# A change to a kernel

A Trainium2 kernel in raw Bass. Each change is traced through the code before it is run; then its result is given, and at the end why.

## The inputs

From the reference program:

~~~python
D_MODEL = 1024
BATCH = 1
SEQ = 512
DEPTH = 1
DEC_BATCH = 8
DEC_SEQ = 1
PAST_LEN = 512
PAGE_SIZE = 128
H_DIFF = 4
DH_DIFF = 64
H_DSA = 8
DH_DSA = 64
H_IDX = 8
DH_IDX = 64
TOPK_MAX = 256
N_GROUPS = 4
EXPERTS_PER_GROUP = 8
N_EXPERTS = N_GROUPS * EXPERTS_PER_GROUP
D_EXPERT = 512
TOP_K_EXPERTS = 2
ROPE_THETA = 10000.0
EPS = 1e-6
Q_BLOCK = 128
DSA_Q_BLOCK = 64
W_DIFF = H_DIFF * 2 * DH_DIFF
W_DSA = H_DSA * DH_DSA
W_IDX_Q = H_IDX * DH_IDX
SPLIT_SIZES = (W_DIFF, W_DIFF, W_DIFF, W_DSA, W_DSA, W_DSA, W_IDX_Q, DH_IDX, H_IDX, D_MODEL, D_MODEL)
P_TOTAL = 3 * W_DIFF + 3 * W_DSA + W_IDX_Q + DH_IDX + H_IDX + 2 * D_MODEL
kernel_name = 'diffattn_dsa_hiermoe_step'
~~~

The reference program's inputs, by name, type and shape:

~~~text
x_prompt: float32 [1, 512, 1024]
x_sample: float32 [8, 1, 1024]
cache_diff_k: float32 [1, 40, 128, 4, 2, 64]
cache_diff_v: float32 [1, 40, 128, 4, 128]
cache_dsa_k: float32 [1, 40, 128, 8, 64]
cache_dsa_v: float32 [1, 40, 128, 8, 64]
cache_idx_k: float32 [1, 40, 128, 64]
page_table: int32 [8, 4]
g_mix: float32 [1, 1024]
w_in: float32 [1, 1024, 5704]
g_q_diff: float32 [1, 64]
g_k_diff: float32 [1, 64]
lam_q1: float32 [1, 64]
lam_k1: float32 [1, 64]
lam_q2: float32 [1, 64]
lam_k2: float32 [1, 64]
g_subln: float32 [1, 128]
g_q_dsa: float32 [1, 64]
g_k_dsa: float32 [1, 64]
w_o_diff: float32 [1, 512, 1024]
w_o_dsa: float32 [1, 512, 1024]
w_out: float32 [1, 1024, 1024]
g_ffn: float32 [1, 1024]
w_group: float32 [1, 1024, 4]
w_router: float32 [1, 1024, 32]
w_gate: float32 [1, 32, 1024, 512]
w_up: float32 [1, 32, 1024, 512]
w_down: float32 [1, 32, 512, 1024]
~~~

## The kernel

This version passes the check below. Parts that the changes do not touch are left out, as marked.

~~~python
import concourse.bass as bass
from concourse import mybir
from contextlib import ExitStack
import numpy as np
F32, I32 = mybir.dt.float32, mybir.dt.int32
ALU = mybir.AluOpType
ACT = mybir.ActivationFunctionType
AX = mybir.AxisListType
D = 1024
KD = D // 128
SEQ, NS = 512, 8
NT = SEQ // 128
TILES = NT + 1
TOK = SEQ + NS
ROWS = [128] * NT + [NS]
H, DH = 8, 64
W = H * DH
# ... lines 18 to 25 left out
NE = NG * EG
DE = 512
CAP = 64
NX = 2 * TOK // CAP
NBLK = NE + NX
# ... lines 31 to 66 left out
class Chain:
    def __init__(self, eng, sem):
        self.eng, self.sem, self.n = eng, sem, 0
    def __call__(self, ins):
        self.n += 1
        ins.then_inc(self.sem, 1)
        self.eng.wait_ge(self.sem, self.n)
def bcast(ap, n, axis):
    shape = list(ap.shape)
    return ap.unsqueeze(axis).to_broadcast(shape[:axis] + [n] + shape[axis:])
ORDER = ["qi", "kw", "ks", "qs", "vs", "kd", "qd", "vd"]
UNITS = [(k, i) for k in ORDER for i in range(TILES)]
# ... lines 79 to 116 left out
def project(nc, io, s):
    U = len(UNITS)
    with ExitStack() as ctx:
        sb = lambda n, sh, dt=F32: ctx.enter_context(nc.sbuf_tensor("p_" + n, sh, dt))
        ps = lambda n, sh: ctx.enter_context(nc.psum_tensor("p_" + n, sh, F32))
        sem = lambda n: s.next_sems.append(nc.alloc_semaphore("p_" + n)) or s.next_sems[-1]
        sq = sb("sq", [128, 2, W])
        ms, rs = sb("ms", [128, 2, H]), sb("rs", [128, 2, H])
# ... lines 125 to 144 left out
        (proj, z_free, squared, ms_ready, rs_ready, y_ready, turned, turn_out, pool_chain, chain, x_ready, x_free, relu_done, relu_used,
         wi_ready, ptab_in, pages_in, kTi_ready, ss_ready, samp, blk0, zs_ready, newk_ready, tb_ready) = map(sem, (
             "proj z_free squared ms_ready rs_ready y_ready turned turn_out pool_chain chain x_ready x_free relu_done "
             "relu_used wi_ready ptab_in pages_in kTi_ready ss_ready samp blk0 zs_ready newk_ready tb_ready").split())
        stored = [sem(f"stored{n}") for n in range(ROWS_KEPT)]
        lams_in, lam_sum, lam_exp, q_stored = map(sem, "lams_in lam_sum lam_exp q_stored".split())
        consts_in, more_in, x_sq, scales, x_scaled, x_turned, evicted, gains_in, tables_made, more_consts = map(
            sem, "consts_in more_in x_sq scales x_scaled x_turned evicted gains_in tables_made more_consts".split())
        x_in = [sem(f"x_in{n}") for n in range(3)]
        x_arrived = [(x_in[0], 16), (x_in[1], 16)] + [(x_in[2], 32)] * (TILES - 2)
        msx, rsx = sb("msx", [128, TILES]), sb("rsx", [128, TILES])
        xn = s.T["kd"][:].rearrange("p j t -> p (j t)").rearrange("p (a d) -> p a d", a=2)
        junk = sq[:].rearrange("p a w -> p (a w)")
        x_bank = [tp, xs, tp, xs, xs]
# ... lines 159 to 165 stand in the diff
        extras = {prompt_units[n // 2]: IDX_STEPS[n:n + 2] for n in range(0, len(IDX_STEPS), 2)}
        y_of = {}
        slot_stores = [0] * ROWS_KEPT
# ... lines 169 to 180 left out
        def take_rows(i):
            p = ROWS[i]
            nc.vector.wait_ge(more_in, 16)
            for h in range(2):
                nc.vector.wait_ge(x_turned, 2 * i + h + 1)
                nc.vector.tensor_tensor(s.xT[:, 4 * h:4 * h + 4, 128 * i:128 * i + p],
                                        x_bank[i][h][:].rearrange("p (j t) -> p j t", j=4)[:, :, 0:p],
                                        bcast(s.gmix[:, 4 * h:4 * h + 4], p, 2), ALU.mult).then_inc(evicted, 1)
# ... lines 189 to 200 left out
        def fold_gains(g):
            nc.vector.wait_ge(gains_in, 80)
            for e in range(2):
                nc.vector.tensor_tensor(s.rg[:, g, e], s.rope[:, e], bcast(s.gains[:, g, :], TILES, 1), ALU.mult).then_inc(tables_made, 1)
# ... lines 205 to 209 left out
        def _(sp):
            sp.dma_start(s.x[:, 0, :], io["x_prompt"][0, 0:128, :]).then_inc(x_in[0], 16)
            sp.dma_start(s.c[:, C_MH:C_END], io["consts"][:, C_MH:C_END]).then_inc(consts_in, 16)
            sp.dma_start(s.ident, io["consts"][:, C_ID:C_LT]).then_inc(consts_in, 16)
# ... lines 214 to 353 left out
        def _(act):
            ns = nt = nx = nz = 0
            for i, p in enumerate(ROWS):
                act.wait_ge(*x_arrived[i])
                if i:
                    act.wait_ge(x_sq, i)
# ... lines 360 to 423 left out
        def _(pool):
# ... lines 425 to 433 left out
            for u, (k, i) in enumerate(UNITS):
                if k in NORMED:
# ... lines 436 to 447 left out
                    nc.gpsimd.tensor_tensor(tb[0:p, :].rearrange("p (h d) -> p h d", h=H), t0[0:p, :].rearrange("p (h d) -> p h d", h=H),
                                            bcast(s.rg[0:p, g, 1, i, :], H, 1), ALU.mult).then_inc(tb_ready, 1)
        @block.vector
        def _(dve):
# ... lines 452 to 459 left out
            def sums(u):
                nonlocal nm
                k, i = UNITS[u]
                if k in NORMED:
# ... lines 464 to 467 left out
                    nc.vector.tensor_reduce(ms[0:p, nm % 2, :], heads(sq[0:p, nm % 2, :]), AX.X, ALU.add).then_inc(ms_ready, 1)
                    nm += 1
            def finish(u):
# ... lines 471 to 495 left out
                else:
# ... lines 497 to 500 left out
                    nc.vector.tensor_tensor(heads(t0[0:p, :]), heads(bank[0:p, :]), bcast(rs[0:p, nr % 2, :], DH, 2), ALU.mult).then_inc(z_free, 1)
# ... lines 502 to 516 left out
                if k not in NORMED:
                    nc.vector.tensor_tensor(vb, src, bcast(sin, hh, 1), ALU.mult).then_inc(z_free, 1)
# ... lines 519 to 617 left out
def attend_prompt(nc, io, s):
    UN, JN = len(A_UNITS), len(JOBS)
    with ExitStack() as ctx:
        sb = lambda n, sh, dt=F32: ctx.enter_context(nc.sbuf_tensor("a_" + n, sh, dt))
        ps = lambda n, sh: ctx.enter_context(nc.psum_tensor("a_" + n, sh, F32))
        sem = lambda n: ctx.enter_context(nc.semaphore("a_" + n))
# ... lines 624 to 626 left out
        osq, on = sb("osq", [128, W]), sb("on", [128, W])
        oms, ors = sb("oms", [128, 4]), sb("ors", [128, 4])
        page, prods, qB, logit = s.key_page, s.key_prod, s.qB, s.logit
        S = [ps(f"S{n}", [128, W]) for n in range(2)]
        T = [ps(f"T{n}", [128, W]) for n in range(2)]
        O = [ps(f"O{n}", [128, W]) for n in range(2)]
        G = [ps(f"G{n}", [128, W]) for n in range(2)]
        (chain, scored, max_ready, p_ready, combined, turned, copied, pv_done, o_sq, o_ms, o_rs,
         pool_chain, o_ready, o_turned, o_done, gate_made, gate_out, k_used, k_summed, inv_ready, p_scaled, s_out) = map(sem, (
             "chain scored max_ready p_ready combined turned copied pv_done o_sq o_ms o_rs "
             "pool_chain o_ready o_turned o_done gate_made gate_out k_used k_summed inv_ready p_scaled s_out").split())
        O_d, O_s = O
        w_more = [sem(f"w_more{n}") for n in range(2)]
# ... lines 640 to 646 stand in the diff
        jobs_upto = lambda n: sum(j[3] <= n - LAG for j in JOBS)
        turns = []
        for q in range(JN):
            turns += [("job", q)] + [("out", t) for t in range(NT) if last_job[t, "d"] == q - OUT_LAG]
        bank_of = {use: T[x % 2] for x, use in enumerate(turns)}
        @block.sync
# ... lines 653 to 754 left out
        def _(act):
# ... lines 756 to 772 left out
            def gate(u):
# ... lines 774 to 777 left out
                nc.scalar.copy(logit[:, u % 3, :], G[u % 2][:, 0:HT]).then_inc(gate_out, 1)
# ... lines 779 to 806 left out
        def _(pool):
# ... lines 808 to 814 left out
            def inverse_rms(t):
# ... lines 816 to 818 left out
                nc.gpsimd.tensor_scalar(ors[:], oms[:], 1.0 / (2 * DH), EPS, ALU.mult, ALU.add).then_inc(pool_chain, 1)
                pool.wait_ge(pool_chain, t + 1)
# ... lines 821 to 827 left out
        def _(dve):
# ... lines 829 to 847 left out
            def output_scaled(t):
# ... lines 849 to 851 left out
                nc.vector.tensor_tensor(on[:].rearrange("p (h e) -> p h e", e=2 * DH), O_d[:].rearrange("p (h e) -> p h e", e=2 * DH),
                                        bcast(ors[:], 2 * DH, 2), ALU.mult).then_inc(o_ready, 1)
# ... lines 854 to 910 left out
OUT_TILES = [0, 1, NT, 2, 3]
HW = DE // 2
# ... lines 913 to 926 left out
def merge(nc, io, s):
    R = NS * H
    with ExitStack() as ctx:
        sb = lambda n, sh, dt=F32: ctx.enter_context(nc.sbuf_tensor("g_" + n, sh, dt))
        ps = lambda n, sh: ctx.enter_context(nc.psum_tensor("g_" + n, sh, F32))
        sem = lambda n: ctx.enter_context(nc.semaphore("g_" + n))
# ... lines 933 to 936 left out
        branch = sb("branch", [128, W])
# ... lines 938 to 946 left out
        od, oq, orr, orx = (sb(n, [128, NB * NS]) for n in ("od", "oq", "orr", "orx"))
        mh = sb("mh", [128, NB * NS])
# ... lines 949 to 957 stand in the diff
        small = scp[:, D:3 * 516]
        geq, gcand, pen, dgr, gexp = (small[:, 4 * n:4 * n + NG] for n in range(5))
        gm, gmin, dd, dl, gs, gden = (small[:, 24 + n:25 + n] for n in range(6))
        Lm, Lm2, C = (small[:, 40 + 32 * n:72 + 32 * n] for n in range(3))
        unfilled, early = small[0:CAP, 232:232 + NE], small[0:CAP, 264:264 + NE]
# ... lines 963 to 983 stand in the diff
        def _(sp):
            for m, (c, b, n) in enumerate(PAGES):
# ... lines 986 to 991 left out
            sp.dma_start(gT[:], io["g_ffn"][0].rearrange("(j p) -> p j", p=128), allow_slow_non_contiguous=True).then_inc(wr_in, 16)
            sp.dma_start(wr[:, :, 0:NG], io["w_group"][0].rearrange("(j p) c -> p j c", p=128)).then_inc(wr_in, 16)
            sp.dma_start(wr[:, :, NG:NG + NE], io["w_router"][0].rearrange("(j p) c -> p j c", p=128)).then_inc(wr_in, 16)
            sp.dma_start(s.gffn[:], io["g_ffn"][0].rearrange("(p j) -> p j", j=KD)).then_inc(wr_in, 16)
# ... lines 996 to 1001 left out
            sp.wait_ge(summed, 2 * TILES)
            load_expert(sp, io, s, 2, 1)
# ... lines 1004 to 1009 stand in the diff
            pool.dma_start(s.wo[1], io["w_o_dsa"][0].rearrange("(j p) c -> p j c", p=128)).then_inc(s.wo_in[1], 16)
            nc.gpsimd.memset(aZ[:], 0.0).then_inc(zeros_ready, 1)
# ... lines 1012 to 1016 left out
            pool.wait_ge(zeros_ready, 2)
            pool.wait_ge(orr_ready, 1)
            nc.gpsimd.tensor_tensor(orx[:], orr[:], mh[:], ALU.pow).then_inc(o_rs, 1)
# ... lines 1020 to 1025 stand in the diff
                nc.gpsimd.tensor_scalar(rs[0:p, i:i + 1], ms[0:p, i:i + 1], 1.0 / D, EPS, ALU.mult, ALU.add).then_inc(pool_chain, 1)
                pool.wait_ge(pool_chain, a + 1)
                nc.gpsimd.tensor_tensor(rs[0:p, i:i + 1], rs[0:p, i:i + 1], s.c[0:p, C_MH:C_MH + 1], ALU.pow).then_inc(rms, 1)
        @block.tensor
        def _(pe):
# ... lines 1031 to 1051 left out
            def summing(i, h, between=()):
                if i == NT:
                    pe.wait_ge(ms_ready, 1)
                if order(i) == 0:
                    pe.wait_ge(merged_ready, KD)
                    pe.wait_ge(w_out_in[h], 16)
                else:
                    pe.wait_ge(x_done, half(i, h) - 2)
# ... lines 1060 to 1068 left out
            def values(c, b):
# ... lines 1070 to 1072 left out
                if b == 0:
                    pe.wait_ge(a_ready, 1 + "ds".index(k))
                    if k == "s":
                        pe.wait_ge(ov_ready, 1)
                for n in range(NPAGE):
                    m = PAGES.index((c, b, n))
                    pe.wait_ge(page_in[m % PLACES], 16 * (m // PLACES + 1))
                    nc.tensor.matmul(acc[32 * n:32 * n + 32, :], aZ[:, n, b, :], page[:, m % PLACES, :], start=b % group == 0,
                                     stop=n > 0 and b % group == group - 1, skip_group_check=True).then_inc(v_used, 1)
                if b % group == group - 1:
                    nc.tensor.matmul(acc[0:32, :], aN[k][:, 32 * (b // group):32 * (b // group) + 32], s.row["v" + k], start=False,
                                     stop=True, skip_group_check=True).then_inc(o_ready, 1)
# ... lines 1085 to 1092 left out
            def norm(i, h):
# ... lines 1094 to 1096 left out
                else:
                    pe.wait_ge(hT_out, half(i, h) - 2)
                pe.wait_ge(x_done, half(i, h))
# ... lines 1100 to 1102 left out
                last.then_inc(h_turned, 1)
            def logit(i):
                a, p = order(i), ROWS[i]
                if a == 0:
                    pe.wait_ge(wr_ready, 1)
                else:
                    pe.wait_ge(tab_in, a)
                for j in range(KD):
                    if j % 4 == 0:
                        pe.wait_ge(hT_out, half(i, j // 4))
                    last = nc.tensor.matmul(ring[2][0:p, 64 * (a % 2):64 * (a % 2) + NG + NE], hT[:, a % 2, j, 0:p], wr[:, j, :],
                                            start=j == 0, stop=j == KD - 1, skip_group_check=True)
                last.then_inc(logits, 1)
            def rank(i):
                a, p = order(i), ROWS[i]
                pe.wait_ge(decided, a + 1)
# ... lines 1119 to 1122 left out
                last.then_inc(ranked, 1)
            def tables(i):
                a, p = order(i), ROWS[i]
                at = lambda k: Rk[0:p, k].rearrange("p h c -> p (h c)")
                if a < TILES - 1:
                    pe.wait_ge(shares_in, a + 1)
                    for k in range(2):
                        last = nc.tensor.matmul(TB, at(k), Wk[0:p, :, k, :], start=a == 0 and k == 0, stop=False, skip_group_check=True)
                    last.then_inc(tabled, 1)
                    return
                pe.wait_ge(tab_in, a + 1)
                for k in range(2):
                    last = nc.tensor.matmul(TBt, at(k), Wk[0:p, 0, k, :], start=False, stop=k == 1, skip_group_check=True)
# ... lines 1136 to 1142 stand in the diff
            m = 0
            for sl in range(SLOTS_A):
                v, vb = VALUES_AT.get(sl, ("", []))
# ... lines 1146 to 1151 left out
                if sl == 0:
                    pe.wait_ge(sel_read, 1)
                    pe.wait_ge(nk_ready, 1)
                    nc.tensor.matmul(O[0:R, 16:32], s.c[0:NS, C_E:C_ET], nk[:].rearrange("b c h -> b (c h)"), start=True, stop=True).then_inc(nk_up, 1)
# ... lines 1156 to 1213 left out
        def _(act):
# ... lines 1215 to 1217 left out
            def exp(m):
# ... lines 1219 to 1221 left out
                nc.scalar.activation(gate_s[:, NS * m:NS * m + NS], g[:, SEQ:TOK], ACT.Sigmoid).then_inc(gs_exp, 1)
                nc.scalar.activation(g[:, 0:SEQ], g[:, 0:SEQ], ACT.Sigmoid).then_inc(g_exp, 1)
            def copy_norm(i, h):
                a, p = order(i), ROWS[i]
                act.wait_ge(h_turned, half(i, h))
                if a >= 2:
                    act.wait_ge(logits, a - 1)
                nc.scalar.copy(hT[:, a % 2, 4 * h:4 * h + 4, 0:p], ring[h][:].rearrange("p (j q) -> p j q", j=4)[:, :, 0:p]).then_inc(hT_out, 1)
            def store_x(i):
                act.dma_start(io["y_p"][128 * i:128 * i + ROWS[i], :] if i < NT else io["y_s"], s.x[0:ROWS[i], i, :]).then_inc(s.x_stored, 16)
            def square(i):
                a, p = order(i), ROWS[i]
                act.wait_ge(x_done, half(i, 1))
                if a:
# ... lines 1236 to 1253 stand in the diff
                act.wait_ge(rms, a + 1)
                nc.scalar.activation(gexp[0:p, :], dgr[0:p, :], ACT.Exp, scale=rs[0:p, i:i + 1], accum_out=gs[0:p, :]).then_inc(weighed, 1)
                act.wait_ge(differ, 2 * a + 2)
                nc.scalar.activation(dl[0:p, :], dd[0:p, :], ACT.Exp, scale=rs[0:p, i:i + 1]).then_inc(weighed, 1)
            gate_load(0)
            gate_load(1)
            for sl in range(SLOTS_A):
# ... lines 1261 to 1266 left out
                if sl - 1 in SOFTMAX_AT:
                    i = "ds".index(SOFTMAX_AT[sl - 1])
                    act.wait_ge(max_ready, i + 1)
# ... lines 1270 to 1298 stand in the diff
            link = Chain(dve, chain)
            v = nc.vector
            iota = lambda n: s.c[:, C_IOTA:C_IOTA + n]
            def merge_tile(m):
# ... lines 1303 to 1310 left out
                v.tensor_tensor(branch[:] if k else dst, ring[m % RING][:], g, ALU.mult).then_inc(y_read, 1)
                if k:
                    dve.wait_ge(y_read, m + 1)
                    v.tensor_tensor(dst, dst, branch[:], ALU.add).then_inc(merged_ready, 1)
            def add_x(i, h):
                dve.wait_ge(summed, half(i, h))
                dve.wait_ge(x_in, 32)
                if i < NT:
                    xs = s.x[:, i, W * h:W * h + W]
                    v.tensor_tensor(xs, S[h][:], xs, ALU.add).then_inc(x_done, 1)
                else:
# ... lines 1322 to 1324 left out
                    ins.then_inc(x_done, 1)
# ... lines 1326 to 1336 left out
            def weigh(k):
# ... lines 1338 to 1347 left out
                v.tensor_scalar(dg[:], s.ident[0:R, 0:R], pr[:, PAST:PAST + 1], None, ALU.mult).then_inc(weights, 1)
            def weights_turned(k):
                dve.wait_ge(p_turned, 1 + "ds".index(k))
                dve.wait_ge(zeros_ready, 1 if k == "d" else 3)
                if k == "d":
# ... lines 1353 to 1355 left out
                    v.tensor_reduce(aN[k][:], P[0:NS, 256:256 + R].rearrange("p (h c) -> p h c", c=2), AX.X, ALU.add).then_inc(a_ready, 1)
                else:
# ... lines 1358 to 1361 left out
                    v.tensor_copy(aN[k][:], P[0:NS, 256:256 + R]).then_inc(a_ready, 1)
            def own_heads(n):
# ... lines 1364 to 1367 left out
                v.tensor_tensor(prod[:].rearrange("p (h d) -> p h d", h=h), acc[:].rearrange("p (h d) -> p h d", h=h),
                                bcast(s.c[:, mask:mask + h], W // h, 2), ALU.mult).then_inc(ov_ready, 1)
# ... lines 1370 to 1387 left out
            def fold_gain():
                link(v.memset(both, -TAKEN))
                link(v.memset(one, -TAKEN))
                dve.wait_ge(wr_in, 64)
                v.tensor_tensor(wr[:], wr[:], bcast(gT[:], NG + NE, 2), ALU.mult).then_inc(wr_ready, 1)
            def decide(i):
                a, p = order(i), ROWS[i]
                on = lambda ap: ap[0:p]
                dve.wait_ge(logits, a + 1)
                LG = ring[2][0:p, 64 * (a % 2):64 * (a % 2) + NG]
                LE = ring[2][0:p, 64 * (a % 2) + NG:64 * (a % 2) + NG + NE]
                oh = s.oh[0:p, i]
                link(v.tensor_reduce(on(gm), LG, AX.X, ALU.max))
                v.tensor_scalar(on(dgr), LG, on(gm), None, ALU.subtract).then_inc(differ, 1)
# ... lines 1402 to 1407 left out
                v.tensor_tensor(on(dd), top[0:p, 1:2], top[0:p, 0:1], ALU.subtract).then_inc(differ, 1)
                link(v.tensor_copy(both[0:p, 0:2], top[0:p, 0:2]))
                link(v.match_replace(on(Lm2), on(both), on(Lm), TAKEN))
                v.tensor_scalar(on(C), on(Lm2), TAKEN, None, ALU.is_equal).then_inc(decided, 1)
                dve.wait_ge(decided, a + 1)
# ... lines 1413 to 1416 left out
            def place(i):
                a, p = order(i), ROWS[i]
                oh, rank = s.oh[0:p, i], s.rank[0:p, i]
                dve.wait_ge(ranked, a + 1)
                if a:
                    dve.wait_ge(tabled, a)
# ... lines 1423 to 1425 left out
                v.tensor_tensor(Rk[0:p, :, 0, :], bcast(iota(CAP)[0:p], 2, 1), bcast(rank, CAP, 2), ALU.is_equal)
                v.tensor_scalar(Wk[0:p, 0], oh, s.c[0:p, C_TOK + i:C_TOK + i + 1], None, ALU.mult).then_inc(tab_in, 1)
            def share(i):
                a, p = order(i), ROWS[i]
                oh, rank, wt = s.oh[0:p, i], s.rank[0:p, i], s.wt[0:p, i]
                v.tensor_tensor(Rk[0:p, :, 1, :], bcast(iota(CAP)[0:p], 2, 1), bcast(rank, CAP, 2), ALU.is_equal)
                dve.wait_ge(weighed, 2 * a + 2)
                link(v.tensor_scalar(gden[0:p], dl[0:p], 1.0, gs[0:p], ALU.add, ALU.mult))
# ... lines 1434 to 1441 stand in the diff
            link(v.tensor_copy(selb[:, PAST:PAST + 1], O[0:R, 0:1]))
            dve.sem_inc(sel_read, 1)
            for i, k in enumerate("ds"):
                link(v.tensor_tensor(prod[0:NS, :], s.row["q" + k], s.row["k" + k], ALU.mult))
                link(v.tensor_reduce(nk[:, i, :], prod[0:NS, :].rearrange("p (h d) -> p h d", h=H), AX.X, ALU.add))
            dve.sem_inc(nk_ready, 1)
# ... lines 1448 to 1453 stand in the diff
                if sl - 1 in SOFTMAX_AT:
                    largest(SOFTMAX_AT[sl - 1])
# ... lines 1456 to 1507 left out
            share(2)
# ... lines 1509 to 1511 left out
            dve.wait_ge(tabled, TILES)
            link(v.tensor_scalar(unfilled, TBt[0:CAP, :], 0.0, NO_ROW, ALU.is_equal, ALU.mult))
            v.scalar_tensor_tensor(s.table[:, 0:NE], TBt[0:CAP, :], -1.0, unfilled, ALU.add, ALU.add).then_inc(table_ready, 1)
            link(v.tensor_scalar(early, TBt[0:CAP, :], 1.0 + SEQ, NO_ROW, ALU.is_lt, ALU.mult))
# ... lines 1516 to 1522 stand in the diff
        ps = lambda n, sh: ctx.enter_context(nc.psum_tensor("e_" + n, sh, F32))
        sem = lambda n: ctx.enter_context(nc.semaphore("e_" + n))
        idx = sb("idx", [CAP, 2], I32)
        xg = s.xg
        xT = sb("xT", [128, 2, KD, CAP])
        hid = sb("hid", [128, HW])
        sig = den = a = hid
        s.ew[1][FIRST].append((4, sb("up", [128, 4 * DE]).rearrange("p (j c) -> p j c", c=DE)))
# ... lines 1531 to 1537 stand in the diff
        X, slot, few, blk, rl = (spare[:, 128 + 10 * n:138 + 10 * n] for n in range(5))
        eid = spare[:, 180:180 + NX + 1]
        unfilled, early = spare[0:CAP, 200:200 + NX], spare[0:CAP, 216:216 + NX]
        cmp = spare[:, 256:256 + NE * NX].rearrange("p (a b) -> p a b", a=NE)
        cmpe = spare[:, 768:768 + NE * NX].rearrange("p (b e) -> p b e", b=NX)
# ... lines 1543 to 1564 stand in the diff
                for h in range(2):
                    last = nc.tensor.matmul(pair(bank[CAP * h:CAP * h + CAP, 0:HW]), xT[:, j, b, :], own(weight_row(s, n, r, b), h),
                                            start=b == 0, stop=b == KD - 1)
            return last
        def turn_hidden():
            for f in range(2):
                last = nc.tensor.transpose(AT[:, f, :], every(a[:], f), s.ident[:])
# ... lines 1572 to 1580 left out
        last_in = [sem(f"last_in{b}") for b in range(4)]
# ... lines 1582 to 1588 left out
        def extra(eng, step, n=None):
            n = extra_blocks(eng) if n is None else n
            with eng.If(n > 0):
                eng.wait_ge(extra_ready, 1)
# ... lines 1593 to 1597 left out
        def _(sp):
# ... lines 1599 to 1605 left out
            def step(sp, b):
                e = sp.value_load(s.ctl[0:1, bass.ds(b, 1)], min_val=0, max_val=NE - 1)
                sp.wait_ge(y_out, b + NE)
                for n, wt in enumerate(EXPERT_WEIGHTS):
                    sp.dma_start(s.ew[n][0][0][1], s.expert(io[wt], e, n)).then_inc(s.ew_in[n][0], 16)
# ... lines 1611 to 1614 left out
        def _(pe):
            def rows(e):
# ... lines 1617 to 1620 left out
            nc.tensor.matmul(CT, s.c[:, C_ONE:C_CM], s.Cpre[:], start=True, stop=True, skip_group_check=True).then_inc(counted, 1)
            rows(0)
            for e in range(NE):
                j = e % 2
                pe.wait_ge(xT_out, e + 1)
                if e >= 2:
                    pe.wait_ge(a_ready, e - 1)
                pe.wait_ge(*weights_in(s, e, 0))
                up_product(G[j], j, 0, e % DEPTH[0]).then_inc(g_done, 1)
                pe.wait_ge(*weights_in(s, e, 1))
                up_product(U[j], j, 1, e % DEPTH[1]).then_inc(u_done, 1)
                if e + 1 < NE:
                    rows(e + 1)
                pe.wait_ge(a_ready, e + 1)
# ... lines 1635 to 1645 left out
            for m in range(M):
                p = ROWS[m // 2]
                last = nc.tensor.matmul(TB, Rk[0:p, m, :], Wk[0:p, m].rearrange("p x b -> p (x b)"), start=m == 0, stop=m == M - 1,
                                        skip_group_check=True)
            last.then_inc(extra_tabled, 1)
            def step(pe, b):
# ... lines 1652 to 1657 left out
                up_product(G[0], 0, 0, 0).then_inc(g_done, 1)
                pe.wait_ge(s.ew_in[1][0], b * 16 + uses(1) * 16 + 16)
                up_product(U[0], 0, 1, 0).then_inc(u_done, 1)
                pe.wait_ge(a_ready, b + NE + 1)
# ... lines 1662 to 1667 left out
        @block.scalar
        def _(act):
            for e in range(NE):
                j = e % 2
# ... lines 1672 to 1693 stand in the diff
        @block.vector
        def _(dve):
            v = nc.vector
            def spread(e):
# ... lines 1698 to 1700 left out
                v.tensor_tensor(xT[:, e % 2], TX[:], bcast(s.gffn[:], CAP, 2), ALU.mult).then_inc(xT_out, 1)
            link = Chain(dve, extra_chain)
            iota = lambda n: s.c[:, C_IOTA:C_IOTA + n]
            oh, rank = s.oh[:].rearrange("p t k e -> p (t k) e"), s.rank[:].rearrange("p t k -> p (t k)")
            wt = s.wt[:].rearrange("p t k -> p (t k)")
# ... lines 1706 to 1718 left out
            def slots_of_blocks():
# ... lines 1720 to 1725 left out
                link(v.tensor_tensor(cmpb, bcast(slot, NX, 2), bcast(s.c[:, C_THR:C_MH], M, 1), ALU.is_ge))
                link(v.tensor_reduce(blk, cmpb, AX.X, ALU.add))
                link(v.tensor_scalar(rl, blk, -float(CAP), None, ALU.mult))
                link(v.tensor_tensor(rl, rl, slot, ALU.add))
            def tables_of_blocks():
                for h in range(2):
                    v.tensor_tensor(Rk[:, :, CAP * h:CAP * h + CAP], bcast(iota(CAP), M, 1), bcast(rl, CAP, 2), ALU.is_equal)
                link(v.tensor_tensor(Bk, bcast(iota(NX), M, 1), bcast(blk, NX, 2), ALU.is_equal))
# ... lines 1734 to 1739 stand in the diff
                link(v.tensor_scalar(unfilled, TB[0:CAP, 0:NX], 0.0, NO_ROW, ALU.is_equal, ALU.mult))
# ... lines 1741 to 1757 stand in the diff
                v.tensor_copy(aT[:], AT[:]).then_inc(aT_out, 1)
                if e + 1 < NE:
                    spread(e + 1)
# ... lines 1761 to 1765 left out
                    tables_of_blocks()
            tables_out()
            def step(dve, b):
# ... lines 1769 to 1778 stand in the diff
            extra(dve, step)
        @block.gpsimd
        def _(pool):
            pool.wait_ge(s.h_stored, 16 * TILES)
# ... lines 1783 to 1804 left out
            def step(pool, b):
                pool.wait_ge(y_added, b * 32 + NE * 32)
                pool.wait_ge(x_turned, b + NE)
                nc.gpsimd.tensor_copy(idx[:, 0:1], s.table[:, bass.ds(b + NE, 1)]).then_inc(idx_ready, 1)
                nc.gpsimd.tensor_copy(idx[:, 1:2], s.to_s[:, bass.ds(b + NE, 1)]).then_inc(idx_ready, 1)
# ... lines 1810 to 1820 left out
def step_kernel(nc, io):
# ... lines 1822 to 1824 left out
    s.rows = nc.dram_tensor("token_rows", (TOK, D), F32, kind="Internal").ap()
# ... lines 1826 to 1830 left out
    with ExitStack() as top:
        sb = tensors(top, "k_")
        sem = lambda n: top.enter_context(nc.semaphore(n))
        s.x = sb("x", [128, TILES, D])
        s.c = sb("c", [128, C_END])
        s.ident = s.c[:, C_ID:C_LT]
# ... lines 1837 to 1841 left out
        s.rowbuf = sb("rows", [128, 6, W])
# ... lines 1843 to 1846 left out
        spare = s.x[:].rearrange("p t d -> p (t d)").rearrange("p (a w) -> p a w", w=W)
        s.key_page, s.key_prod, s.qB = spare[:, 0:KEY_PLACES], spare[:, 4:6], spare[:, 6:8]
        s.logit = s.x[:].rearrange("p t d -> p (t d)")[:, 8 * W:8 * W + 3 * HT].rearrange("p (n t) -> p n t", n=3)
        s.w_in = [sem(f"w_in{n}") for n in range(2)]
        s.key_in = [sem(f"key_in{n}") for n in range(KEY_PLACES)]
        s.v_stored = sem("v_stored")
        s.qB_in = [sem(f"qB_in{n}") for n in range(2)]
        s.wo_in = [sem(f"wo_in{n}") for n in range(2)]
# ... lines 1855 to 1872 left out
        sb = tensors(top, "x_")
        s.page = sb("page", [128, PLACES, W])
        s.w_out = sb("w_out", [128, 2, KD, W])
        s.merged = sb("merged", [128, NT, D])
        s.oh = sb("oh", [128, TILES, 2, NE])
        s.rank, s.wt = sb("rank", [128, TILES, 2]), sb("wt", [128, TILES, 2])
        s.Cpre = sb("Cpre", [128, NE])
# ... lines 1880 to 1886 stand in the diff
        down = lambda ap: ap.rearrange("p (j c) -> p j c", c=D)
        flat = lambda ap: ap.rearrange("p j c -> p (j c)")
        whole = lambda *slots: [[(0, ap)] for ap in slots]
        x, spare_rows = s.x[:].rearrange("p t d -> p (t d)"), s.rowbuf[:, 0:2].rearrange("p n w -> p (n w)")
        s.ew = [whole(s.w[:, 0], up(s.oTs[:].rearrange("p k j t -> p (k j t)")[:, 0:KD * DE]), s.w_out[:, 0], up(x[:, 0:KD * DE])),
                whole(s.w[:, 1], up(s.side[:]), up(flat(s.merged[:]))) + [[(0, up(spare_rows)), (2, up(x[:, KD * DE:]))]],
                whole(down(flat(s.xT[:])[:, 0:4 * D]), down(flat(s.page[:])), down(flat(s.w_out[:, 1])))]
        s.ew_in = [[sem(f"ew_in{n}{j}") for j in range(DEPTH[n])] for n in range(3)]
        s.xg_in = [sem(f"xg_in{n}") for n in range(2)]
        s.x_stored, s.h_stored = sem("x_stored"), sem("h_stored")
# ... lines 1897 to 1918 left out
~~~

## The check

Each version is built for the chip and then run in the instruction-level simulator with its race detector on. The run must end, and the outputs must be finite and agree with the reference within bounds. A version can fail by a data race, a semaphore race, a deadlock, NaN or inf, wrong values, a read of memory that it has not written, or a refusal by the build. The simulator fills memory that was never written with NaN and refuses most reads of bytes that still belong to an earlier tile. The race detector takes semaphore waits and drains, with what follows from them, as order. Queue order serves between TensorE's matmuls and transposes, except in the row-tile case below; on another engine it does not order a compute instruction's write after an earlier compute instruction's read, whatever the distance. It also counts as data races, when nothing orders them, two engines on one PSUM bank and 32-partition quadrant, reads included; two matmuls from different row tiles of one tiling mode into one bank and quadrant; and two Pool instructions in which different Q7 cores both read or both write the same 16 partitions, the cores being counted from each operand's start partition. A wait on an engine's compute instruction covers its earlier compute instructions. Most reads of SBUF or PSUM bytes last written under another tensor's name are refused, padding included.

## Change 1, to the kernel above

~~~diff
--- before.py
+++ after.py
@@ -159,7 +159,7 @@
         lams = t0[:, 0:4 * DH].rearrange("p (n d) -> p n d", n=4)
         lprod = t0[:, 4 * DH:6 * DH].rearrange("p (n d) -> p n d", n=2)
         lsum, lexp = t0[:, 6 * DH:6 * DH + 2], t0[:, 6 * DH + 2:6 * DH + 4]
-        block = ctx.enter_context(nc.Block())
+        block = ctx.enter_context(nc.Block(no_gpsimd_drain=True))
         SAMPLE_AT = IDX_FROM
         X_SAMPLE = PAIRS + 3
         prompt_units = [u for u in range(IDX_FROM + 2, U) if UNITS[u][1] < NT]
@@ -640,7 +640,7 @@
         logit_stored = [sem(f"logit_stored{n}") for n in range(3)]
         page_in, qB_in = s.key_in, s.qB_in
         nc.clear_and_free_semaphores(s.next_sems)
-        block = ctx.enter_context(nc.Block())
+        block = ctx.enter_context(nc.Block(no_gpsimd_drain=True))
         pairs_before = lambda n: sum(k == "d" and h % 2 for _, k, h in A_UNITS[:n])
         singles_before = lambda n: sum(k == "s" for _, k, _ in A_UNITS[:n])
         last_job = {(t, kind): max(q for q, j in enumerate(JOBS) if j[:2] == (t, kind)) for t in range(NT) for kind in "ds"}
@@ -949,9 +949,8 @@
         S0, P, O = ps("S0", [128, W]), ps("P", [128, W]), s.bankO
         S = [S0, P]
         wr, gT = sb("wr", [128, KD, NG + NE]), sb("gT", [128, KD])
-        ms, rs = sb("ms", [128, TILES]), sb("rs", [128, TILES])
+        ms, rs = sb("ms", [128, TILES]), s.rs
         rows = s.rowbuf[:].rearrange("p n w -> p (n w)")
-        hn = rows[:, 0:D]
         hT = rows[:, D:3 * D].rearrange("p (a j q) -> p a j q", a=2, j=KD)
         raw_s = rows[0:NS, D:3 * D]
         junk = scp[:, 0:D]
@@ -963,21 +962,22 @@
         prank = small[:, 296:296 + 2 * NE].rearrange("p (k e) -> p k e", k=2)
         top, both, one = (small[:, 368 + 8 * n:376 + 8 * n] for n in range(3))
         Rk = branch[:, 0:4 * CAP].rearrange("p (k h c) -> p k h c", k=2, h=2)
-        Wk = branch[:, 4 * CAP:4 * CAP + 4 * NE].rearrange("p (x k e) -> p x k e", x=2, k=2)
-        TB, TBt, TBw = O[:, 256:256 + 2 * NE], O[:, 256:256 + NE], O[:, 256 + NE:256 + 2 * NE]
+        Wk = branch[:, 4 * CAP:4 * CAP + 6 * NE].rearrange("p (x k e) -> p x k e", x=3, k=2)
+        TB, TBt, TBw = O[:, 256:256 + 3 * NE], O[:, 256:256 + NE], O[:, 256 + NE:256 + 3 * NE]
         (made, g_exp, gs_exp, y_read, chain, merged_ready, raw_ready, turned, summed, x_done, x_in, sel_up, sel_read, nk_ready, nk_up,
          nk_read, sc_ready, max_ready, p_ready, weights, p_turned, a_ready, v_used, o_ready, ov_ready, ext_ready,
          oq_ready, o_sum, orr_ready, o_rs, oT_ready, ms_ready, zeros_ready) = map(sem, (
              "made g_exp gs_exp y_read chain merged_ready raw_ready turned summed x_done x_in sel_up sel_read nk_ready nk_up "
              "nk_read sc_ready max_ready p_ready weights p_turned a_ready v_used o_ready ov_ready ext_ready "
              "oq_ready o_sum orr_ready o_rs oT_ready ms_ready zeros_ready").split())
-        (wr_in, wr_ready, x_sq, pool_chain, rms, hn_ready, h_turned, hT_out, logits, differ, decided, weighed, ranked, tab_in, shares_in, tabled,
-         table_ready) = map(sem, ("wr_in wr_ready x_sq pool_chain rms hn_ready h_turned hT_out logits differ decided weighed ranked tab_in "
+        (wr_in, wr_ready, x_sq, pool_chain, rms, h_turned, hT_out, logits, differ, decided, weighed, ranked, tab_in, shares_in, tabled,
+         table_ready) = map(sem, ("wr_in wr_ready x_sq pool_chain rms h_turned hT_out logits differ decided weighed ranked tab_in "
                                   "shares_in tabled table_ready").split())
+        rs_clear = sem("rs_clear")
         w_out_in = [sem(f"w_out_in{n}") for n in range(2)]
         gate_in = [sem(f"gate_in{n}") for n in range(2)]
         page_in = [sem(f"page_in{n}") for n in range(PLACES)]
-        block = ctx.enter_context(nc.Block())
+        block = ctx.enter_context(nc.Block(no_gpsimd_drain=True))
         order = OUT_TILES.index
         half = lambda i, h: 2 * order(i) + h + 1
         @block.sync
@@ -1004,6 +1004,7 @@
             sp.wait_ge(s.h_stored, 16 * TILES)
             load_expert(sp, io, s, 2, 2)
             sp.wait_ge(s.x_stored, 16 * TILES)
+            sp.wait_ge(x_sq, TILES)
             load_expert(sp, io, s, FIRST, 0)
         @block.gpsimd
         def _(pool):
@@ -1020,6 +1021,7 @@
             pool.wait_ge(v_used, 2 * NPAGE * NS)
             pool.dma_start(s.x[:, 0:NT, :], io["x_prompt"][0].rearrange("(i p) d -> p i d", p=128)).then_inc(x_in, 16)
             pool.dma_start(s.x[0:NS, NT, :], io["x_sample"][:, 0, :]).then_inc(x_in, 16)
+            pool.wait_ge(rs_clear, 1)
             for a, i in enumerate(OUT_TILES):
                 p = ROWS[i]
                 pool.wait_ge(x_sq, a + 1)
@@ -1136,7 +1138,7 @@
                 last.then_inc(tabled, 1)
                 pe.wait_ge(shares_in, a + 1)
                 for k in range(2):
-                    last = nc.tensor.matmul(TBw, at(k), Wk[0:p, 1, k, :], start=False, stop=k == 1, skip_group_check=True)
+                    last = nc.tensor.matmul(TBw, at(k), Wk[0:p, 1:3, k, :], start=False, stop=k == 1, skip_group_check=True)
                 last.then_inc(tabled, 1)
             nc.tensor.matmul(P[0:R, :], s.c[0:NS, C_E:C_ET], s.sel_s[:, 0:PAST], start=True, stop=True)
             nc.tensor.matmul(O[0:R, 0:1], s.c[0:NS, C_E:C_ET], s.sel_s[:, PAST:PAST + 1], start=True, stop=True).then_inc(sel_up, 1)
@@ -1236,18 +1238,10 @@
                     act.wait_ge(x_sq, a)
                 nc.scalar.activation(junk[0:p, :], s.x[0:p, i, :], ACT.Square, accum_out=ms[0:p, i:i + 1]).then_inc(x_sq, 1)
                 if i != OUT_TILES[-1]:
-                    store_x(i)
-            def scale(i):
-                a, p = order(i), ROWS[i]
-                act.wait_ge(rms, a + 1)
-                if a:
-                    act.wait_ge(s.h_stored, 16 * a)
-                nc.scalar.activation(hn[0:p, :].rearrange("t (j q) -> t j q", j=KD), s.x[0:p, i, :].rearrange("t (q j) -> t j q", j=KD), ACT.Copy,
-                                     scale=rs[0:p, i:i + 1]).then_inc(hn_ready, 1)
-                act.wait_ge(hn_ready, a + 1)
-                act.dma_start(s.rows[128 * i:128 * i + p, :], hn[0:p, :]).then_inc(s.h_stored, 16)
-                if i == OUT_TILES[-1]:
-                    store_x(i)
+                    store_rows(i)
+                store_x(i)
+            def store_rows(i):
+                act.dma_start(s.rows[128 * i:128 * i + ROWS[i], :], s.x[0:ROWS[i], i, :]).then_inc(s.h_stored, 16)
             def shares(i):
                 a, p = order(i), ROWS[i]
                 act.wait_ge(differ, 2 * a + 1)
@@ -1270,29 +1264,26 @@
                     nc.scalar.activation(pr[:], sc[:], ACT.Exp, bias=nb[:, i:i + 1], scale=DH ** -0.5, accum_out=sm[:, i:i + 1]).then_inc(p_ready, 1)
                 exp(sl)
             square(0)
-            scale(0)
             copy_norm(0, 0)
             copy_norm(0, 1)
             shares(0)
             copy_norm(1, 0)
             square(1)
             copy_norm(1, 1)
-            scale(1)
             square(NT)
             copy_norm(NT, 0)
             copy_norm(NT, 1)
-            scale(NT)
             shares(1)
             copy_norm(2, 0)
             copy_norm(2, 1)
             square(2)
-            scale(2)
             shares(NT)
             shares(2)
             copy_norm(3, 0)
+            act.wait_ge(x_done, 2 * TILES)
+            store_rows(3)
             copy_norm(3, 1)
             square(3)
-            scale(3)
             shares(3)
         @block.vector
         def _(dve):
@@ -1434,8 +1425,9 @@
                 link(v.reciprocal(wt[:, 0:1], gden[0:p]))
                 link(v.tensor_tensor(wt[:, 1:2], wt[:, 0:1], dl[0:p], ALU.mult))
                 for k in range(2):
-                    last = v.tensor_scalar(Wk[0:p, 1, k], oh[:, k, :], wt[:, k:k + 1], None, ALU.mult)
-                last.then_inc(shares_in, 1)
+                    v.tensor_scalar(Wk[0:p, 1, k], oh[:, k, :], wt[:, k:k + 1], None, ALU.mult)
+                dve.wait_ge(rms, a + 1)
+                v.tensor_scalar(Wk[0:p, 2], oh, rs[0:p, i:i + 1], None, ALU.mult).then_inc(shares_in, 1)
                 link(v.tensor_tensor(s.Cpre[0:p], s.Cpre[0:p], C[0:p], ALU.add))
             dve.wait_ge(sel_up, 1)
             link(v.tensor_copy(selb[:, 0:PAST], P[0:R, :]))
@@ -1448,6 +1440,7 @@
             link(v.memset(s.oh[:], 0.0))
             link(v.memset(s.rank[:], 0.0))
             link(v.memset(s.wt[:], 0.0))
+            v.memset(rs[:], 0.0).then_inc(rs_clear, 1)
             link(v.memset(s.Cpre[:], 0.0))
             jb = lambda ap: ap.rearrange("p (j b) -> p j b", j=NB)
             for sl in range(SLOTS_A):
@@ -1516,7 +1509,7 @@
             link(v.scalar_tensor_tensor(s.to_s[:, 0:NE], TBt[0:CAP, :], -1.0 - SEQ, early, ALU.add, ALU.add))
             share(3)
             dve.wait_ge(tabled, TILES + 1)
-            v.tensor_copy(s.share[:, 0:NE], TBw)
+            v.tensor_copy(s.share[:, :, 0:NE], TBw.rearrange("p (x e) -> p x e", x=2))
 def experts(nc, io, s):
     with ExitStack() as ctx:
         sb = lambda n, sh, dt=F32: ctx.enter_context(nc.sbuf_tensor("e_" + n, sh, dt))
@@ -1531,7 +1524,7 @@
         aT = sb("aT", [128, 2, 128])
         y = [sb(f"y{n}", [CAP, D]) for n in range(2)]
         TX, AT = ps("TX", [128, KD, CAP]), s.bankO[:, 0:256].rearrange("p (f t) -> p f t", f=2)
-        CT, TB = s.bankO[:, 320:320 + NE], s.bankO[:, 352:352 + 2 * NX]
+        CT, TB = s.bankO[:, 320:320 + NE], s.bankO[:, 352:352 + 3 * NX]
         spare = s.w[:, 0].rearrange("p j c -> p (j c)")
         M = 2 * TILES
         cnt, xe, Xi, Xex = (spare[:, NE * n:NE * n + NE] for n in range(4))
@@ -1543,22 +1536,22 @@
         big = spare[:, 1280:1280 + M * NE].rearrange("p (m e) -> p m e", m=M)
         cmpb = spare[:, 1600:1600 + M * NX].rearrange("p (m b) -> p m b", m=M)
         Bk = spare[:, 1760:1760 + M * NX].rearrange("p (m b) -> p m b", m=M)
-        Wk = spare[:, 1920:1920 + 2 * M * NX].rearrange("p (m x b) -> p m x b", m=M, x=2)
-        Rk = spare[:, 2240:2240 + M * 2 * CAP].rearrange("p (m c) -> p m c", m=M)
+        Wk = spare[:, 1920:1920 + 3 * M * NX].rearrange("p (m x b) -> p m x b", m=M, x=3)
+        Rk = spare[:, 2400:2400 + M * 2 * CAP].rearrange("p (m c) -> p m c", m=M)
         G, U, Y = ([ps(f"{k}{n}", [128, w]) for n in range(2)] for k, w in (("G", W), ("U", W), ("Y", W)))
         (x_turned, xT_out, g_done, u_done, gated, chain, a_ready, a_turned, aT_out, d_done, y_out, idx_ready, x_started, y_added, y_passed, counted, extra_chain, extra_in,
          extra_tabled, extra_ready, extra_counted) = map(sem, (
             "x_turned xT_out g_done u_done gated chain a_ready a_turned aT_out d_done y_out idx_ready x_started y_added y_passed counted extra_chain extra_in "
             "extra_tabled extra_ready extra_counted").split())
         xg_in = s.xg_in
-        block = ctx.enter_context(nc.Block())
+        block = ctx.enter_context(nc.Block(no_gpsimd_drain=True))
         own = lambda ap, h: ap.rearrange("p (q f) -> p q f", f=4)[:, :, 2 * h:2 * h + 2]
         pair = lambda ap: ap.rearrange("p (q f) -> p q f", f=2)
         every = lambda ap, f: ap.rearrange("p (q f) -> p f q", f=2)[:, f, :]
         uses = lambda n: len(range(0, NE, DEPTH[n]))
         def turn_rows(j):
             for b in range(KD):
-                last = nc.tensor.transpose(TX[:, b, :], xg[j][:, 128 * b:128 * b + 128], s.ident[0:CAP, 0:CAP])
+                last = nc.tensor.transpose(TX[:, b, :], xg[j].rearrange("s (q b) -> s b q", b=KD)[:, b, :], s.ident[0:CAP, 0:CAP])
             return last
         def up_product(bank, j, n, r):
             for b in range(KD):
@@ -1672,22 +1665,22 @@
                 act.wait_ge(g_done, e + 1)
                 if e:
                     act.wait_ge(a_ready, e)
-                nc.scalar.activation(sig[:], G[j][:, 0:HW], ACT.Sigmoid).then_inc(gated, 1)
+                nc.scalar.activation(sig[:], G[j][:, 0:HW], ACT.Sigmoid, scale=s.share[:, 1, e:e + 1]).then_inc(gated, 1)
                 act.wait_ge(d_done, e + 1)
                 if e >= 2:
                     act.wait_ge(y_added, 32 * (e - 1))
                 for h in range(2):
                     last = nc.scalar.activation(y[j][:, W * h:W * h + W], Y[j][CAP * h:CAP * h + CAP, :], ACT.Copy,
-                                                scale=s.share[CAP * h:CAP * h + CAP, e:e + 1])
+                                                scale=s.share[CAP * h:CAP * h + CAP, 0, e:e + 1])
                 last.then_inc(y_out, 1)
             def step(act, b):
                 act.wait_ge(g_done, b + NE + 1)
-                nc.scalar.activation(sig[:], G[0][:, 0:HW], ACT.Sigmoid).then_inc(gated, 1)
+                nc.scalar.activation(sig[:], G[0][:, 0:HW], ACT.Sigmoid, scale=s.share[:, 1, bass.ds(b + NE, 1)]).then_inc(gated, 1)
                 act.wait_ge(d_done, b + NE + 1)
                 act.wait_ge(y_added, b * 32 + NE * 32)
                 for h in range(2):
                     last = nc.scalar.activation(y[0][:, W * h:W * h + W], Y[0][CAP * h:CAP * h + CAP, :], ACT.Copy,
-                                                scale=s.share[CAP * h:CAP * h + CAP, bass.ds(b + NE, 1)])
+                                                scale=s.share[CAP * h:CAP * h + CAP, 0, bass.ds(b + NE, 1)])
                 last.then_inc(y_out, 1)
                 act.nop()
             extra(act, step)
@@ -1734,6 +1727,8 @@
                 for k in range(2):
                     own = lambda ap: ap.rearrange("p (t k) b -> p t k b", k=2)[:, :, k]
                     v.tensor_tensor(own(Wk[:, :, 0, :]), own(Bk), bcast(s.c[:, C_TOK:C_THR], NX, 2), ALU.mult)
+                for k in range(2):
+                    v.tensor_tensor(own(Wk[:, :, 2, :]), own(Bk), bcast(s.rs[:], NX, 2), ALU.mult)
                 v.tensor_tensor(Wk[:, :, 1, :], Bk, bcast(wt, NX, 2), ALU.mult).then_inc(extra_in, 1)
             def tables_out():
                 dve.wait_ge(extra_tabled, 1)
@@ -1741,17 +1736,18 @@
                 link(v.scalar_tensor_tensor(s.table[:, NE:NBLK], TB[0:CAP, 0:NX], -1.0, unfilled, ALU.add, ALU.add))
                 link(v.tensor_scalar(early, TB[0:CAP, 0:NX], 1.0 + SEQ, NO_ROW, ALU.is_lt, ALU.mult))
                 link(v.scalar_tensor_tensor(s.to_s[:, NE:NBLK], TB[0:CAP, 0:NX], -1.0 - SEQ, early, ALU.add, ALU.add))
-                v.tensor_copy(s.share[:, NE:NBLK], TB[:, NX:2 * NX]).then_inc(extra_ready, 1)
+                v.tensor_copy(s.share[:, :, NE:NBLK], TB[:, NX:3 * NX].rearrange("p (x b) -> p x b", x=2)).then_inc(extra_ready, 1)
             spread(0)
             for e in range(NE):
                 j = e % 2
                 dve.wait_ge(gated, e + 1)
-                v.tensor_tensor(den[:], sig[:], G[j][:, 0:HW], ALU.mult).then_inc(chain, 1)
+                scale = s.share[:, 1, e:e + 1]
+                v.scalar_tensor_tensor(den[:], G[j][:, 0:HW], scale, sig[:], ALU.mult, ALU.mult).then_inc(chain, 1)
                 dve.wait_ge(chain, e + 1)
                 dve.wait_ge(u_done, e + 1)
                 if e:
                     dve.wait_ge(a_turned, e)
-                v.tensor_tensor(a[:], den[:], U[j][:, 0:HW], ALU.mult).then_inc(a_ready, 1)
+                v.scalar_tensor_tensor(a[:], U[j][:, 0:HW], scale, den[:], ALU.mult, ALU.mult).then_inc(a_ready, 1)
                 dve.wait_ge(a_turned, e + 1)
                 if e:
                     dve.wait_ge(d_done, e)
@@ -1769,10 +1765,11 @@
                 dve.wait_ge(x_turned, b + NE + 1)
                 v.tensor_tensor(xT[:, 0], TX[:], bcast(s.gffn[:], CAP, 2), ALU.mult).then_inc(xT_out, 1)
                 dve.wait_ge(gated, b + NE + 1)
-                v.tensor_tensor(den[:], sig[:], G[0][:, 0:HW], ALU.mult).then_inc(chain, 1)
+                scale = s.share[:, 1, bass.ds(b + NE, 1)]
+                v.scalar_tensor_tensor(den[:], G[0][:, 0:HW], scale, sig[:], ALU.mult, ALU.mult).then_inc(chain, 1)
                 dve.wait_ge(chain, b + NE + 1)
                 dve.wait_ge(u_done, b + NE + 1)
-                v.tensor_tensor(a[:], den[:], U[0][:, 0:HW], ALU.mult).then_inc(a_ready, 1)
+                v.scalar_tensor_tensor(a[:], U[0][:, 0:HW], scale, den[:], ALU.mult, ALU.mult).then_inc(a_ready, 1)
                 dve.wait_ge(a_turned, b + NE + 1)
                 v.tensor_copy(aT[:], AT[:]).then_inc(aT_out, 1)
                 dve.nop()
@@ -1880,7 +1877,8 @@
         s.gffn = sb("gffn", [128, KD])
         s.table, s.ctl = sb("table", [CAP, NBLK], I32), sb("ctl", [1, NX + 1], I32)
         s.to_s = sb("to_s", [CAP, NBLK], I32)
-        s.share = sb("share", [128, NBLK])
+        s.share = sb("share", [128, 2, NBLK])
+        s.rs = sb("rs", [128, TILES])
         s.bankO = top.enter_context(nc.psum_tensor("x_O", [128, W], F32))
         s.xg = [s.rowbuf[0:CAP, 2 * n + 2:2 * n + 4, :].rearrange("p a w -> p (a w)") for n in range(2)]
         up = lambda ap: ap.rearrange("p (j c) -> p j c", c=DE)
~~~

### Trace

1. The hunks in order.
- `project`, `attend_prompt`, `merge`, `experts`: `nc.Block(no_gpsimd_drain=True)`.
- `merge` buffers: `rs` becomes `s.rs`; `hn` goes. `Wk` grows to x=3 in `branch`, `TB` to `O[:, 256:352]`, `TBw` to 64 columns. Semaphore `hn_ready` goes and `rs_clear` comes.
- SP adds `wait_ge(x_sq, TILES)`. Pool adds `wait_ge(rs_clear, 1)`. The last table matmul takes `Wk[0:p, 1:3, k, :]`.
- ACT: `scale(i)` goes; `store_rows` sends raw `s.x` to `s.rows`.
- DVE: `share` writes `Wk[0:p, 2]` from `rs`; memset of `rs`; the copy to `s.share` has two planes.
- `experts`: `TB` is 3*NX wide, `Wk` and `Rk` are laid out anew, `turn_rows` is strided, sigmoid takes a scale, two products become `scalar_tensor_tensor`, and the extra tables gain a plane.
- `s.share` is [128, 2, NBLK]; `s.rs` is [128, TILES].

2. Mathematics. Before, rows were stored as x*r in the order "t (q j) -> t j q", and block b of 128 was transposed. Now rows hold raw x, and `xg[j].rearrange("s (q b) -> s b q", b=KD)[:, b, :]` picks element q*8+b. Column q of the old block b was the same element, so the permutation moves to the read. `gffn` is loaded as "(p j) -> p j" and still fits. The gate is sigmoid(r*G), then (G*r)*sig, then (U*r)*den, which equals silu(rG)*(rU). No factor r is lost or doubled: plane 0 still holds the router share for `y`.

3. Is the scale on the right partition? `up_product` writes tokens at `CAP*h`, so partition 64h+c is slot c. The table's lhsT is `Rk` as "p (h c)" with both h equal, so all 128 output partitions hold the duplicated slots. In the extra tables `Rk` is filled for both halves as well. The scale `s.share[:, 1, e:e+1]` is [128, 1] and matches.

4. Table sizes. NE=32 and CAP=64 (TILES=5, NX=2*520//64=16, NBLK=48). `Wk` in merge is columns 256 to 448 of `branch`'s 512. `TB` ends at 352 of 512. For a=0..3, [p,3,32] is 96 columns into 96. For the last, `TBt` takes 32 and `TBw` takes [p,2,32], 64 into columns 288 to 352. `start=a == 0 and k == 0` covers all 96 columns, clearing the bank's bits and then setting these, so later flagless matmuls add. In `experts`, `TB` is 352 to 400 and clear of `CT` (320 to 352) and `AT` (0 to 256). `Wk` is 1920 to 2400 and `Rk` 2400 to 3680, inside 8*512=4096. `Bk` ends at 1920. No overlap.

5. Counts. `share` gives one `shares_in` as before, now on the last of three writes, and a wait on it covers the earlier two. `tabled` is 1..4 for a=0..3, then 5 and 6; the waits are TILES=5 and TILES+1=6. WAR on `Wk[.,2]`: the PE read for tile a-1 ends with `tabled` = a, which `place` awaits before `share`. The cross-tile write is therefore ordered, given that `place(i)` comes ahead of `share(i)`; part of that loop is left out, but plane 1 needs the same order.

6. Who writes `rs` first? `v.memset(rs[:], 0.0).then_inc(rs_clear, 1)` fills all 128x5. Pool awaits `rs_clear` 1, then writes `rs[0:p, i]`. For NT only rows 0..7 are overwritten and the rest stay 0. `bcast(s.rs[:], NX, 2)` in `experts` thus reads no unwritten byte. DVE waits `rms` a+1 before each read, 5 at the last, so the later block's read is covered. Could the `rms` wait deadlock? DVE already waited `weighed` 2a+2, and ACT issues those after its own `rms` wait. It adds no new dependence. `rs_clear` comes before the slot loop, and DVE's route there needs only `sel_up` from PE.

7. ACT order for the last tile: `copy_norm(3,0)`, wait `x_done` 10, `store_rows(3)`, `copy_norm(3,1)`, `square(3)`. Is the wait a cycle? `copy_norm(3,1)` needs `h_turned` 10, and `norm(3,1)` itself waits `x_done` 10. `add_x(3,1)` waits `summed` 10, from PE `summing(3,1)`, which waits `x_done` 8. Could PE place `norm(3,1)` between? It does not stand there in the kernel before, which passed: needing 10, it would hold up `summing(3,1)` and hang, and the change does not move it. None of this depends on `copy_norm(3,1)`. No cycle.

8. `h_stored`: `store_rows` is called for 0, 1, NT, 2 in `square` and for 3 explicitly, 5*16=80. `x_stored`: `store_x` in each of five squares, 80. Each store follows a wait on `x_done` for both halves. The rows need no buffer now, so the removed `h_stored` waits guarded only `hn`.

9. SP `load_expert(2, 2)` after `h_stored` 80 may start earlier than before. Its target by the table is `w_out[:, 1]`. The fifth store follows `x_done` 10, hence `summed` 10, so PE has finished with it. `load_expert(FIRST, 0)` overwrites `x[:, 0:4096]`. Its readers after `add_x` are both stores (80 and 80 awaited), the squares (`x_sq` 5 awaited) and PE `norm`. The last `norm` is covered because `square(3)` is issued after ACT's wait for `h_turned` 10. Without the new `x_sq` line the square of tile 3 would be open, as a DMA issue says nothing of the ACTIVATE in front of it; the line closes it.

10. Block without the Pool drain. Does any Pool access stay unordered at the boundary? In `project` the last printed Pool product raises `tb_ready`, in `attend_prompt` the rms work leads to `o_rs`, which `output_scaled` should consume. In `merge` the last Pool instruction raises `rms` to 5, awaited by ACT and DVE. Pool's DMAs there raise `x_in`, `wo_in` and `w_out_in`, and `add_x` waits `x_in` 32. Semaphore clears after `project` need Pool's increments ordered before them; some Pool lines and the `tb_ready` wait are left out, so this rests on the printed shape. The Trainium skill does not say what this flag does.

11. Operands. `scalar_tensor_tensor` has one PSUM tensor (G or U) and one SBUF tensor, with a [128,1] fp32 SBUF scalar. "PSUM — Partial Sum Buffer" allows VectorE one tensor input from PSUM, so it is legal. All start at partition 0. The in-place `hid` is elementwise at the same index, and `chain` is awaited between the two. In `step` the scalar is `s.share[:, 1, bass.ds(b + NE, 1)]` on DVE, a register-held scalar address. ACT used that form already; on DVE it is new. No printed limit speaks against it.

12. Stale slots: unfilled slots have plane 1 = 0, since no row matches. Then sigmoid(0) = 0.5 and G*0*0.5 = 0 while G is finite. `xg` lies in `rowbuf` columns 1024 to 3072, formerly `hT`, which is finite activations under the same tensor name. The raw rows are finite too.

13. `s.share` plane writes at NE:NBLK on DVE run beside ACT reads of columns below NE: disjoint bytes. Extra steps wait `extra_ready`, carried by the copy. The first copy of `TBw` ends merge on DVE, and that engine's drain stays. In `tables_of_blocks` the `Bk` write is linked before the new products, and `extra_in` sits on the last product. SBUF growth is about 200 bytes per partition.

14. Weighing: no fault was established. The riskiest new access is the load over `s.x` against the square and the row stores, closed by `sp.wait_ge(x_sq, TILES)` with `h_stored` and `x_stored` at 80. The residue is the undrained Pool at block ends and the register-addressed DVE scalar. The forecast is a pass.

Verdict before the run: it passes the check (chance of passing: 80 in 100).

### Result

The version passed the check. It also gave the right result on a Trainium2 chip.

## Why change 1 passed

A near version failed with a data race:

~~~text
RaceCondition: Single-core race (core 0)
WRITE(k_x) without proper synchronization with prior op READ(k_x) which is Activation instruction #395, but this WRITE is only synchronized with Activation instructions through #391. The current op is SDMA packets on HWDGE queue of SP (qSPDynamicHW) engines 0,1,2,3,4,5,6,7,8,9,10,11,12,13,14,15 (#248 on engine 0).
Prior Instruction I-6922 : ACT Activation wait:S[g_x_sq]>=4 out=[dt.float32@g_scp_set:[[1548, 128], [1, 1024]], dt.float32@g_ms_set+3:[[5, 128], [1, 1]]] in=[dt.float32@k_x_set+3072:[[5120, 128], [1, 1024]], 0, 1, 0] func=ActivationFunctionType.Square  update:S[g_x_sq]++1
[cut]
~~~

From that version to this one:

~~~diff
--- before.py
+++ after.py
@@ -1005,4 +1005,5 @@
             load_expert(sp, io, s, 2, 2)
             sp.wait_ge(s.x_stored, 16 * TILES)
+            sp.wait_ge(x_sq, TILES)
             load_expert(sp, io, s, FIRST, 0)
         @block.gpsimd
~~~

The tightest place is SP's `load_expert(sp, io, s, FIRST, 0)`, which writes expert weights over `s.x`, up to column 4096 by `up(x[:, 0:KD * DE])`. `square(3)` reads columns 3072 to 4096 of it. In the kernel before, `scale(3)` waited for `rms` 5, which Pool raises only after `x_sq` 5, and only then called `store_x(3)`. So `x_stored` at 80 implied that the square had finished.

The change deletes `scale`, and `store_x(i)` now follows the ACTIVATE in `square` with no wait between them. Both only read `s.x`, so the store itself is harmless, but its completion no longer vouches for the square. `sp.wait_ge(x_sq, TILES)` restores that order.

The near version lacks only this line. Its message names the pair: the SP queue's write of `k_x` against ACT I-6922, a Square that reads `k_x_set+3072`, waits for `S[g_x_sq]>=4` and would raise it to 5. The write was ordered only through Activation #391, the read being #395. The deciding rule comes from the message and the stated check: semaphore waits make order, and issuing a DMA after an ACTIVATE does not show that the ACTIVATE is done.

The trace in hindsight. The forecast was right, and step 9 decided it: it listed the readers of `s.x`, saw that the stores' semaphores do not cover the square of tile 3, and named the line that closes it. The near run confirms that claim exactly. Step 10 rested on left-out Pool lines and on an unknown flag, step 13 on an assumed drain of DVE at the block's end, and step 5 partly on the left-out order of `place` and `share`. The pass settles these doubts for the checker, and the register-addressed scalar of step 11 built. The chip run gave the right result, which supports the version there but proves no ordering on every schedule.

To carry over. When a block is removed from between an engine's read and the DMA store whose semaphore releases the buffer, check whether a wait in that block made the store's completion cover the read. If it did, whoever overwrites the buffer needs the read ordered before it again, here by a wait on the reader's own semaphore.
